# A change to a kernel

A Trainium2 kernel in Tile. Each change is traced through the code before it is run; then its result is given, and at the end why.

## The inputs

From the reference program:

~~~python
D_MODEL = 1024
BATCH = 1
SEQ = 512
DEPTH = 1
N_MEM = 256
D_MIX = D_MODEL
HEAD_DIM = 64
RET_WIDTH = D_MIX // 2
RWKV_WIDTH = D_MIX - RET_WIDTH
RET_HEADS = RET_WIDTH // HEAD_DIM
RWKV_HEADS = RWKV_WIDTH // HEAD_DIM
RET_CHUNK = 128
ROPE_BASE = 10000.0
DECAY_LORA = 64
AAA_LORA = 64
GATE_LORA = 160
RET_PROJ = 4 * RET_WIDTH
RWKV_PROJ = 3 * RWKV_WIDTH + DECAY_LORA + AAA_LORA + GATE_LORA
D_IN_PROJ = RET_PROJ + RWKV_PROJ
XATTN_HEADS = 4
XATTN_HEAD_DIM = D_MODEL // XATTN_HEADS
D_FF = 4 * D_MODEL
RMS_EPS = 1e-6
GN_EPS_RET = 1e-5
GN_EPS_RWKV = 64e-5
N_MIXERS = 4
N_HEADS_TOTAL = D_MODEL // HEAD_DIM
HPM = N_HEADS_TOTAL // N_MIXERS
GW = HPM * HEAD_DIM
MIX_WIDTH = GW * N_MIXERS
DIFF_QK_DIM = HEAD_DIM // 2
D_FF_2 = 2816
CONV_WIDTH = 3
NUM_BUCKETS = 32
MAX_EXACT = NUM_BUCKETS // 2
MAX_DISTANCE = 128
N_BIAS_HEADS = 2 * HPM
Q_BLOCK = 128
CMP_LEN = 32
CMP_STRIDE = 16
SEL_LEN = 64
N_SEL = 16
WINDOW = 512
FORCED_SCORE = 1.0e4
NEG = -1.0e30
EPS = 1e-6
def setup_inputs(seed=0):
    out = dict(first_inputs(seed))
    for name, value in second_inputs(seed + 1).items():
        if name != "x":
            out[name + "_2"] = value
    return out
def setup_inputs(seed=0):
    import zlib
    import numpy as np
    out = dict(_drawn_inputs(seed))
    spreads = {}
    factors = {'ret_gn_w': 2.909,
     'ret_gn_b': 6.914,
     'rwkv_w_up': 8.0,
     'rwkv_a0': 3.73,
     'rwkv_a_up': 3.728,
     'rwkv_k_k': 3.344,
     'rwkv_k_a': 2.977,
     'rwkv_gn_w': 3.242,
     'rwkv_gn_b': 8.0,
     'norm_xattn': 8.0,
     'norm_mem': 7.541,
     'norm_mix_g_2': 8.0,
     'norm_ffn_g_2': 8.0,
     'diff_qnorm_g_2': 8.0,
     'diff_knorm_g_2': 8.0,
     'diff_lambda_2': 24.256,
     'diff_subln_g_2': 41.865,
     'fox_qnorm_g_2': 8.0,
     'fox_knorm_g_2': 8.0,
     'fox_b_f_2': 36.571,
     'nsa_qnorm_g_2': 8.0,
     'nsa_knorm_g_2': 8.0,
     'ffn_conv_b_2': 23.691,
     'nsa_pe_2': 3.518}
    for name, (base, spread) in spreads.items():
        noise = np.random.default_rng([zlib.crc32(name.encode()), seed]).standard_normal(out[name].shape)
        drawn = base * np.exp(spread * noise) if base else spread * noise
        out[name] = __import__('jax').numpy.asarray(drawn.astype(out[name].dtype))
    for name, factor in factors.items():
        out[name] = (out[name] * factor).astype(out[name].dtype)
    return out
~~~

## The kernel

This version passes the check below. Parts that the changes do not touch are left out, as marked.

~~~python
import itertools
import math
from contextlib import ExitStack
import numpy as np
import concourse.bass as bass
import concourse.tile as tile
from concourse import mybir
F32 = mybir.dt.float32
F32R = mybir.dt.float32r
I32 = mybir.dt.int32
AF = mybir.ActivationFunctionType
OP = mybir.AluOpType
AX = mybir.AxisListType
PSUM = bass.MemoryType.PSUM
DRAM = bass.MemoryType.DRAM
S = 512
D = 1024
NT = 4
KT = 8
MEM = 256
FF = 4096
FF2 = 2816
EPS = 1e-6
LNEXP, SILU, SIGM = "natural_log_exp_and_others", "silu_and_others", "sigmoid_and_others"
SETS = {AF.Ln: (LNEXP,), AF.Exp: (LNEXP,), AF.Silu: (SILU,), AF.Sin: (SILU,), AF.Sigmoid: (SIGM,), AF.Tanh: (SIGM, SILU)}
NE = 10
PEND = 1
FI = (0, 1, 3, 4, 9, 12, 15, 17, 19, 22, 23, 24, 25, 27, 30, 32)
LA = 2
RAW2 = 1
MID = 2
ADB = 2
# ... lines 33 to 40 stand in the diff
BP = (0, 1, 2, 3)
KAPPA = math.exp(-0.5)
OFFS = 32.0 * KAPPA
SH_PERM = np.concatenate([np.arange(64) + 64 * h for j in range(4) for h in (2 * j + 1, 2 * j)])
def _cols(v):
    v = np.asarray(v).reshape(-1)
    n = -(-v.size // 128)
    out = np.zeros(n * 128, v.dtype)
    out[:v.size] = v
    return out.reshape(n, 128).T
def _rows(a):
    a = np.asarray(a)
    out = np.zeros((128, a.shape[1]), a.dtype)
    out[:a.shape[0]] = a
    return out
def _bucket(dist):
    n = np.maximum(dist, 0)
    f = np.float32
    large = 16 + (np.log(np.maximum(n, 1).astype(f) / f(16)) / f(math.log(128 / 16)) * f(16)).astype(np.int32)
    return np.where(n < 16, n, np.minimum(large, 31))
def _tables(x):
    f = np.float32
    sh = SH_PERM
    half = np.arange(128) // 64
    s, t = np.arange(128)[:, None], np.arange(128)[None]
    tm = {"norm_mix": _cols(x["norm_mix"])}
    t0, tr, t1, t2, tb = {}, {}, {}, {}, {}
    t0["ident"] = np.eye(128, dtype=f)
    t0["ones"] = np.ones((128, 128), f)
    t0["omean"] = np.full((128, 128), 1.0 / D, f)
    t0["bones"] = (half[:, None] == half[None]).astype(f)
    t0["sel32"] = np.tile(np.eye(32, dtype=f), (4, 1))
    for n in ("norm_mem", "norm_xattn", "norm_mlp", "norm_final", "norm_mix_g_2", "norm_ffn_g_2", "ada_b_2", "c_2"):
# ... lines 74 to 81 stand in the diff
    i = np.arange(128, dtype=np.float64)
    gq, gc = np.zeros((128, 4, 128)), np.zeros((128, 4))
    for h in range(8):
        r = slice(64 * (h % 2), 64 * (h % 2) + 64)
        gq[r, h // 2] = np.exp(log_g[h] * (i + 1.0))
        gc[r, h // 2] = np.exp(128.0 * log_g[h])
    tr["gq"] = gq.reshape(128, 512).astype(f)
    tr["gk"] = (np.exp(-log_g[None] * (i[:, None] + 1.0)) / 8.0).astype(f)
    tr["gc"] = gc.astype(f)
    tr["inv"] = np.broadcast_to((10000.0 ** (-np.arange(32, dtype=f) / 32)).astype(f), (128, 32))
    t1["id2"] = np.concatenate([np.eye(64), np.eye(64)]).astype(f)
    for n in ("ret_gn_w", "ret_gn_b"):
        tr[n] = _cols(x[n])
    for n in ("rwkv_gn_w", "rwkv_gn_b"):
        t1[n] = _cols(x[n])
    mu = np.asarray(x["rwkv_mu"])[0]
    t1["mu_r"] = _cols(mu[:512][sh])
    t1["mu_k"] = _cols(mu[512:1024][sh])
    t1["mu_v"] = _cols(mu[1024:1536])
    t1["mu_l"] = _cols(mu[1536:1664])
    t1["mu_g"] = _cols(mu[1664:1824])
    for n in ("w0", "a0", "k_k", "k_a"):
        t1[n] = _cols(np.asarray(x["rwkv_" + n])[0][sh])
    t1["r_k"] = _cols(np.asarray(x["rwkv_r_k"]).reshape(-1)[sh])
    t1["waup"] = np.concatenate([np.asarray(x["rwkv_w_up"])[0][:, sh], np.asarray(x["rwkv_a_up"])[0][:, sh]])
    g = np.asarray(x["rwkv_g_up"])[0]
    t1["gup0"] = g[:128]
    t1["gup1"] = _rows(g[128:])
    quarter = np.arange(128) // 32
    t2["bmean32"] = ((quarter[:, None] == quarter[None]) / 32.0).astype(f)
    d = s - np.arange(512)[None] + 384
    t2["neg"] = np.where(d < 0, f(-1e30), f(0))
    t2["negs"] = np.where(d <= 0, f(-1e30), f(0))
    dist = np.arange(512)
    tb["onehot"] = _rows((np.arange(32)[:, None] == _bucket(dist)[None]).astype(f))
# ... lines 117 to 119 left out
    t2["nsel"] = _rows(nsel.reshape(4, 512))
    t2["cvalid"] = (np.arange(128)[:, None] >= 31).astype(f)
    rep = lambda v, n: np.tile(np.asarray(v).reshape(-1), n)[:, None]
    t2["dq"], t2["dk"] = rep(x["diff_qnorm_g_2"], 4), rep(x["diff_knorm_g_2"], 4)
    t2["sub"] = rep(x["diff_subln_g_2"], 2)
    t2["fq"], t2["fk"] = rep(x["fox_qnorm_g_2"], 2), rep(x["fox_knorm_g_2"], 2)
    t2["nq"] = rep(x["nsa_qnorm_g_2"], 2)
    nk = np.asarray(x["nsa_knorm_g_2"])[0]
    t2["nkc"] = rep(nk[0], 2)
    t2["nsw"] = np.concatenate([nk[1], nk[2]])[:, None]
    t2["bf"] = _cols(x["fox_b_f_2"])
    t2["lam"] = np.broadcast_to(np.asarray(x["diff_lambda_2"]).reshape(1, 128), (128, 128))
    tb["rel"] = _rows(np.asarray(x["rel_bias_2"]))
    t2["pe"] = np.asarray(x["nsa_pe_2"])[0].transpose(0, 2, 1).reshape(128, 32)
    cw = np.asarray(x["ffn_conv_w_2"])[0]
    for i in range(3):
        t2[f"cw{i}"] = _cols(cw[i])
    t2["cb"] = _cols(x["ffn_conv_b_2"])
    return t0, tr, t1, t2, tb, tm
# ... lines 139 to 143 left out
def _weights(x):
    out = []
    def add(w, cols, rows=None):
# ... lines 147 to 149 left out
    sl = lambda o, n=256: slice(o, o + n)
# ... lines 151 to 215 left out
class _Program:
# ... lines 217 to 243 left out
        return self.tc.tile_pool(name="ps", bufs=1, space=PSUM, reuse_waits="tile")
    def bank(self, tag):
        return self.ps.tile([128, 512], F32, tag=tag, bufs=self.pbufs[tag], name=tag)
    def mmps(self):
        return self.bank("mm")
    def axps(self):
        return self.bank("ax")
    def act(self, out, in_, func=AF.Copy, **k):
        want = SETS.get(func)
        if want is None:
            return self.nc.scalar.activation(out=out, in_=in_, func=func, **k)
        if self.aset not in want:
            self.aset = want[0]
            load = self.nc.scalar.preload_act_table_set(self.aset).ins
            for x in self.aseg:
                self.after(load, x)
            self.aload, self.aseg = load, []
        i = self.nc.scalar.activation(out=out, in_=in_, func=func, **k)
        self.after(i.ins, self.aload)
        self.aseg.append(i.ins)
        return i
# ... lines 265 to 267 left out
    def tt(self, out, a, b, op, eng=None):
        return (eng or self.nc.vector).tensor_tensor(out, a, b, op=op)
# ... lines 270 to 275 left out
    def mm(self, out, lhsT, rhs, start, stop, **k):
        return self.nc.tensor.matmul(out, lhsT, rhs, start=start, stop=stop, **k)
    def tr(self, out, in_):
        n = in_.shape[0]
        return self.nc.tensor.transpose(out, in_, self.c["ident"][:n, :n])
    def split(self, hi, lo, src):
        self.act(hi, src)
        self.tt(lo, src, hi.bitcast(F32), OP.subtract)
    def half(self, src, n, i):
        t = self.wp.tile([128, 1024], F32, tag="wraw", bufs=2, name="wraw")[:, :n]
        return t, src[:, i * n:(i + 1) * n]
    def halves(self, src):
        out = []
        for i in range(2):
            t, s = self.half(src, src.shape[1] // 2, i)
# ... lines 291 to 293 left out
    def fetch(self, nk, ncol, between=None):
        nc = self.nc
        n = nk * ncol
        src = self.a["weights"][self.woff:self.woff + 128 * n].rearrange("(p c) -> p c", p=128)
        self.woff += 128 * n
        hi, lo = [self.wp.tile([128, 2048], F32R, tag=t, name=t)[:, :n] for t in ("whi", "wlo")]
        for i in range(2):
            r, s = self.half(src, n // 2, i)
            for z in range(2 if between else 1):
                m = n // 4 if between else n // 2
                c = slice(z * m, (z + 1) * m)
                d = slice(i * n // 2 + z * m, i * n // 2 + (z + 1) * m)
# ... lines 306 to 319 left out
    def gemm_t(self, acts, evac, n=512, base=0, kmajor=False, ks=None, sh=None, tag="mm", mid=None):
# ... lines 321 to 324 left out
        cols = [slice(m * 128, m * 128 + 128) for m in range(ncol // 128)]
        if kmajor:
            bias = [()] * len(cols)
            if sh is not None:
# ... lines 329 to 336 left out
                for m, c in enumerate(cols):
                    self.tr(pc[:, 2 * m:2 * m + 2], row[:, c])
# ... lines 339 to 370 left out
    def gemm_n(self, acts, evac, nt=NT, kmajor=False, tag="mm"):
        nk, ncol, hi, lo = self.chunk()
        ah, al = acts
        tok = lambda t: slice(128 * t, 128 * t + 128)
        if kmajor:
            ps = [self.axps()[:, :ncol] for _ in range(nt)]
            for k in range(nk):
                for t, o in enumerate(ps):
                    self.mm3(o, ah(k)[:, tok(t)], al(k)[:, tok(t)], hi[:, k], lo[:, k], k == 0, k == nk - 1)
            def drain(fn=evac):
                for t, o in enumerate(ps):
                    fn(t, 1, o.unsqueeze(1))
            return drain() if evac else drain
        out = []
        for g in range(0, nt, 2):
            ps = self.bank(tag)
            for i in range(2):
                t = tok(g + i)
# ... lines 389 to 409 left out
    def first_norm(self, GA, p1, pr, xp):
# ... lines 411 to 432 left out
        for n, t in zip("cs", tabs):
            v = pr.tile([128, NT, 2, 32], F32, name="scaled" + n)
            self.tt(v.rearrange("p t z e -> p t (z e)"), t.rearrange("p t z e -> p t (z e)"),
                    rc.unsqueeze(2).broadcast_to([128, NT, 64]), OP.mult)
# ... lines 437 to 448 left out
    def rope_tables(self, pr, rp):
# ... lines 450 to 455 left out
        self.tt(ang, pf.unsqueeze(2).broadcast_to([128, NT, 32]),
                self.c["inv"].unsqueeze(1).broadcast_to([128, NT, 32]), OP.mult)
# ... lines 458 to 494 left out
    def ret_half(self, u, acts, rt, tabs, rc=None, finish=None, drain=None):
        nc, c = self.nc, self.c
        cosd, sins = tabs
        qN = rt.tile([128, NT, 256], F32, tag="qN", name="qN")
        kN = rt.tile([128, NT, 256], F32, tag="kN", name="kN")
        vN = rt.tile([128, NT, 256], F32, tag="vN", name="vN")
        sg = rt.tile([128, 2, S], F32, tag="sg", name="sg")
        def rope(dst, scale):
            def evac(t0, n, ps):
                t = slice(t0, t0 + n)
                p4 = ps.rearrange("p i (h e) -> p i h e", e=64)
                t1 = rt.tile([128, 2, 4, 64], F32, tag="rope1", bufs=2, name="rope1")[:, :n]
                t2 = rt.tile([128, 2, 4, 2, 32], F32, tag="rope2", bufs=2, name="rope2")[:, :n]
                cs = cosd[:, t].rearrange("p i z e -> p i (z e)").unsqueeze(2).broadcast_to([128, n, 4, 64])
                self.tt(t1, p4, cs, OP.mult)
                for z in range(2):
                    sn = sins[:, t, z].unsqueeze(2).broadcast_to([128, n, 4, 32])
                    src = ps.rearrange("p i (h z e) -> p i h z e", z=2, e=32)[:, :, :, 1 - z]
                    self.tt(t2[:, :, :, z], src, sn, OP.mult)
                o = dst[:, t].rearrange("p i (h e) -> p i h e", e=64)
                t2f = t2.rearrange("p i h z e -> p i h (z e)")
                if scale is None:
                    self.tt(o, t1, t2f, OP.add, nc.gpsimd)
                else:
                    self.tt(t1, t1, t2f, OP.add, nc.gpsimd)
                    self.tt(o, t1, scale.broadcast_to([128, n, 4, 64]), OP.mult, nc.gpsimd)
            return evac
        def ev_v(t0, n, ps):
            if rc is None:
                self.act(vN[:, t0:t0 + n], ps)
                return
            for i in range(n):
                self.act(vN[:, t0 + i], ps[:, i], AF.Copy, scale=rc[:, t0 + i:t0 + i + 1])
        gk = c["gk"][:, 4 * u:4 * u + 4].unsqueeze(1).unsqueeze(3)
        if drain:
            drain[0](rope(qN, None))
            drain[1](rope(kN, gk))
        else:
            self.gemm_n(acts, rope(qN, None))
            self.gemm_n(acts, rope(kN, gk))
# ... lines 535 to 546 left out
        for t in range(3):
            for j in range(2):
                for h in range(2):
                    f = slice(128 * j + 64 * h, 128 * j + 64 * h + 64)
                    self.mm(kv[64 * h:64 * h + 64, t, j], kN[:, t, f], vN[:, t, f], True, True)
        R = rt.tile([128, 3, 2, 64], F32, tag="R", name="R")
        gc = c["gc"][:, 2 * u:2 * u + 2].unsqueeze(2).broadcast_to([128, 2, 64])
# ... lines 554 to 557 left out
        for j in range(2):
            jj = 2 * u + j
            f = slice(128 * j, 128 * j + 128)
            qT = rt.tile([128, S], F32, tag="qT", bufs=2, name="qT")
            kT = rt.tile([128, S], F32, tag="kT", bufs=2, name="kT")
            pq = self.axps()
            for t in range(NT):
                self.tr(pq[:, 128 * t:128 * t + 128], qN[:, t, f])
            gq = c["gq"][:, 128 * jj:128 * jj + 128].unsqueeze(1).broadcast_to([128, 4, 128])
            self.tt(qT.rearrange("p (t i) -> p t i", t=4), pq.rearrange("p (t i) -> p t i", t=4), gq, OP.mult)
            pk = self.axps()
            for t in range(NT):
                self.tr(pk[:, 128 * t:128 * t + 128], kN[:, t, f])
            self.act(kT, pk)
            sT = rt.tile([128, 2, NT, 128], F32, tag="sT", bufs=1, name="sT")
            for h in range(2):
                r = slice(64 * h, 64 * h + 64)
                sp = self.axps().rearrange("p (t i) -> p t i", t=NT)
                for t in range(NT):
                    tok = slice(128 * t, 128 * t + 128)
                    self.mm(sp[:, t], kT[r, tok], qT[r, tok], True, True)
                cm = c["causal"].unsqueeze(1).broadcast_to([128, 4, 128])
                self.tt(sT[:, h], sp, cm, OP.mult)
            yp = self.axps()
            for t in range(NT):
                tok = slice(128 * t, 128 * t + 128)
                for h in range(2):
                    r = slice(64 * h, 64 * h + 64)
                    self.mm(yp[r, tok], vN[:, t, 128 * j + 64 * h:128 * j + 64 * h + 64], sT[:, h, t], True, t == 0)
                    if t:
                        self.mm(yp[r, tok], R[r, t - 1, j], qT[r, tok], False, True)
            y = rt.tile([128, S], F32, tag="y", bufs=2, name="y")
            self.act(y, yp)
            z = self.group_norm(rt, y, 1e-5, self.hgw[:, jj:jj + 1], self.p["ret_gn_b"][:, jj:jj + 1])
# ... lines 592 to 606 left out
    def t2(self, name):
        return self.rw.tile([128, S], F32, tag="t2", bufs=self.n2, name=name)
    def tv(self, name):
        return self.rw.tile([128, S], F32, tag="tv", bufs=4, name=name)
    def t4(self, name):
        return self.rw.tile([128, 2 * S], F32, tag="t4", bufs=self.n4, name=name)
# ... lines 613 to 617 left out
    def rwkv(self, acts, GA, p1, pers, rw):
        self.p1, self.rw, self.pers = p1, rw, pers
        self.n2, self.n4 = N2, N4
# ... lines 621 to 640 left out
        for op in ORDER.split():
            if op[0] == "m":
                for _ in range(int(op[1])):
# ... lines 644 to 650 left out
            elif op[0] == "b":
                self.rwkv_b(int(op[1]))
            else:
                gens = [self.rwkv_c(int(q), st[int(q)], gl, yw) for q in op[1:]]
                while gens:
                    gens = [g for g in gens if next(g, 0)]
        for k in range(4):
            self.split(y[0][:, 4 + k], y[1][:, 4 + k], yw[k])
        return y, o, [self.gemm_t(self.acts_of(y), None, base=4 * i, ks=[4, 5, 6, 7], kmajor=True, tag=t) for i, t in enumerate(HOLD)]
    def rwkv_lora(self, acts):
        nc, p, p1 = self.nc, self.p, self.p1
        wa = p1.tile([128, S], F32, tag="wa", name="wa")
        gl = [p1.tile([128, S], F32, tag=f"gl{i}", name=f"gl{i}") for i in range(2)]
        def ev(m, ps):
            if m == 0:
                self.shift(wa, ps, "mu_l", 0)
                self.act(wa[0:64], wa[0:64], AF.Tanh)
            else:
                self.shift(gl[m - 1], ps, "mu_g", m - 1)
                self.act(gl[m - 1], gl[m - 1], AF.Sigmoid)
        self.gemm_t(acts, ev)
        self.gemm_t(acts, ev, base=2)
        both = p1.tile([128, 4128], F32, tag="lo16", name="sgwa")
        sall = both[:, :2080].rearrange("p (j c i) -> p j c i", j=4, i=65)
        aall = both[:, 2080:].rearrange("p (j s) -> p j s", s=S)
        nc.gpsimd.memset(sall[:, :, :, 0:1], 0.0)
        for j in range(4):
            f = slice(128 * j, 128 * j + 128)
            pw = self.axps()
            self.mm(pw, p["waup"][0:64, f], wa[0:64], True, True)
            self.act(sall[:, j, :, 1:], pw.rearrange("p (c i) -> p c i", i=64), AF.Sigmoid, bias=p["w0"][:, j:j + 1])
            pa = self.axps()
# ... lines 683 to 696 stand in the diff
        col = slice(j, j + 1)
        r, k = self.t2("r"), self.t2("k")
        self.gemm_t(acts, lambda m, ps: self.shift(r if m == 0 else k, ps, "mu_r" if m == 0 else "mu_k", j))
        if j % 2 == 0:
            for m in range(2):
                vs[j + m] = self.tv("v")
            self.gemm_t(acts, lambda m, ps: self.shift(vs[j + m], ps, "mu_v", j + m))
        v = vs[j]
        yield
        flat = sgw.rearrange("p c i -> p (c i)")
        nc.vector.tensor_tensor_scan(flat, c["reset"], flat, 0.0, OP.mult, OP.add)
        Pt = self.rw.tile([128, 8, 65], F32, tag="Pt", name="Pt")
        self.act(Pt, sgw, AF.Exp, scale=-KAPPA, bias=self.const(OFFS))
        Q = sgw[:, :, 1:]
        ch = lambda t: t.rearrange("p (c i) -> p c i", i=64)
        self.act(Q, Q, AF.Exp, scale=KAPPA, bias=self.const(-OFFS))
        pc = p1.tile([128, 8], F32, name=f"pc{j}")
        self.ts(pc, Pt[:, :, 64], math.exp(-OFFS))
        sq = self.t2("sq")
        self.act(sq, k, AF.Square, scale=p["k_k"][:, col])
        ss = self.axps()
        self.mm(ss, c["bones"], sq, True, True)
        rn = sq
        self.ts(rn, ss, 1e-24, None, OP.max)
        self.act(rn, rn, AF.Ln, scale=2.0 ** 30)
        self.act(rn, rn, AF.Exp, scale=-0.5, bias=self.const(15.0 * math.log(2.0)))
        kk = self.t2("kk")
        self.tt(kk, rn, rn, OP.mult)
        self.stt(kk, ss, 1e-24, kk, OP.max, OP.mult)
        self.stt(rn, kk, 3.0, rn, OP.subtract, OP.mult)
# ... lines 727 to 744 stand in the diff
        self.tt(yb[:, 1], v, bo, OP.mult)
        R = self.pers.tile([128, NT, 4, 64], F32, name=f"R{j}")
        bN = self.pers.tile([128, NT, 128], F32, name=f"bN{j}")
# ... lines 748 to 781 stand in the diff
            w = slice(64 * z, 64 * z + 64)
            for t in range(NT):
                for h in range(2):
# ... lines 785 to 799 stand in the diff
        nc = self.nc
        U = self.rw.tile([128, 2 * S], F32, tag="U", bufs=NU, name="U").rearrange("p (s t) -> p s t", s=32)
        N = self.rw.tile([128, 8, 32], F32, tag="subN", name="subN")
        src = self.tsc[j].rearrange("u b s t -> (u b) (s t)")
        for q in range(4):
            r = slice(32 * q, 32 * q + 32)
            nc.gpsimd.dma_start(U[r].rearrange("p s t -> p (s t)"), src)
        nc.gpsimd.memset(N, 0.0)
        for q in range(4):
            r = slice(32 * q, 32 * q + 32)
            nc.gpsimd.memset(N[r].rearrange("p c t -> p (c t)")[:, q:256:36], 1.0)
        for s in range(31):
            n, w = s // 4 + 1, 31 - s
            v = self.rw.tile([128, 256], F32, tag="subt", bufs=2, name="subt")[:, :n * w]
            v = v.rearrange("p (c t) -> p c t", t=w)
            eng = nc.gpsimd if j in BP else nc.vector
            self.tt(v, N[:, 0:n, s:s + 1].broadcast_to([128, n, w]),
                    U[:, s:s + 1, s + 1:32].broadcast_to([128, n, w]), OP.mult, eng)
            o = N[:, 0:n, s + 1:32]
            self.tt(o, o, v, OP.add, eng)
        dst = self.nsc[j].rearrange("u b (c q) t -> q (u b) c t", q=4)
        for q in range(4):
            nc.gpsimd.dma_start(dst[q], N[32 * q:32 * q + 32])
# ... lines 823 to 833 stand in the diff
        def blocks(M, src, dst, fin):
            for g in range(2):
                ps = self.axps().rearrange("p (t f) -> p t f", t=2)
                for t in range(2):
                    for h in range(2):
                        for z in range(2):
                            q = slice(64 * z + src, 64 * z + src + 32)
                            self.mm(ps[64 * z + dst:64 * z + dst + 32, t, 128 * h:128 * h + 128],
                                    M[q, 4 * h + 2 * g + t], Wf[q, 2 * g + t, 128 * h:128 * h + 128], True, True)
                for z in range(2):
                    q = slice(64 * z + dst, 64 * z + dst + 32)
                    fin(z, Wf[q, 2 * g:2 * g + 2], ps[q])
        def copy(z, o, ps):
            if z:
                nc.vector.tensor_copy(o, ps)
            else:
                self.act(o, ps)
        blocks(D, 0, 0, copy)
        yield 1
        blocks(to, 0, 32, lambda z, o, ps: self.tt(o, o, ps, OP.add))
        yield 1
        blocks(D, 32, 32, copy)
        yield 1
        FT = self.t2("FT").rearrange("p (z t e) -> p z t e", z=2, t=NT)
        Hs = self.t2("Hs").rearrange("p (z t e) -> p z t e", z=2, t=NT)
        pcv = pc.rearrange("p (t z) -> p z t", z=2)
        id2 = c["id2"].unsqueeze(1).broadcast_to([128, NT, 64])
        for z in range(2):
            w = slice(64 * z, 64 * z + 64)
            pf = self.axps()[:, :256].rearrange("p (t e) -> p t e", t=NT)
            for t in range(NT):
                for h in range(2):
                    self.mm(pf[64 * h:64 * h + 64, t], W[w, t, 3 * h], bN[w, t, 64 * h:64 * h + 64], True, True)
            self.tt(FT[:, z], pf, id2, OP.add)
            ph = self.axps()[:, :256].rearrange("p (t e) -> p t e", t=NT)
            for t in range(NT):
                for h in range(2):
                    self.mm(ph[64 * h:64 * h + 64, t], bN[w, t, 64 * h:64 * h + 64], W[w, t, 1 + h], True, True)
# ... lines 872 to 884 stand in the diff
        yield 1
        Sx = self.t2("Sx").rearrange("p (n e) -> p n e", n=8)
        yi = self.axps()
        for n in range(1, 8):
            t, z = divmod(n - 1, 2)
            if n == 1:
                nc.vector.tensor_copy(Sx[:, 1], Hs[:, 0, 0])
            else:
                ps = self.axps()
                for h in range(2):
                    r = slice(64 * h, 64 * h + 64)
                    self.mm(ps[r, :64], FT[r, z, t], Sx[r, n - 1], True, True)
                self.stt(Sx[:, n], ps[:, :64], pc[:, n - 1:n], Hs[:, z, t], OP.mult, OP.add)
            for h in range(2):
                r = slice(64 * h, 64 * h + 64)
                self.mm(yi[64 - 64 * h:128 - 64 * h, 64 * n:64 * n + 64], Sx[r, n], rt[r, 64 * n:64 * n + 64], True, True)
            yield 1
        y = yb[:, 0]
        self.tt(y[:, 64:], y[:, 64:], yi[:, 64:], OP.add)
        z = self.group_norm(None, y, 64e-5, self.hgw[:, j:j + 1], p["rwkv_gn_b"][:, j:j + 1], self.t2)
        self.tt(z, z, yb[:, 1], OP.add)
        pg = self.axps()
        f = slice(128 * j, 128 * j + 128)
        self.mm(pg, p["gup0"][:, f], gl[0], True, False)
        self.mm(pg, p["gup1"][:, f], gl[1], False, True)
        yw[j] = self.tv("yw")
        self.tt(yw[j], z, pg, OP.mult)
    def mem_kv(self, GA):
        nc = self.nc
        x = self.rw.tile([128, KT, MEM], F32, name="mx")
        nc.scalar.dma_start(x, self.a["memT"].rearrange("p (k s) -> p k s", s=MEM))
        yield
        acc, sq, y, r = [t[:, z * MEM:(z + 1) * MEM] for t in (self.t2("macc"), self.t2("mr")) for z in range(2)]
        for k in range(KT):
            self.act(sq if k else acc, x[:, k], AF.Square)
# ... lines 920 to 928 left out
        yield
# ... lines 930 to 935 left out
        yield
# ... lines 937 to 940 left out
        for i in range(4):
            self.gemm_t(acts, ev_k, n=MEM, base=2 * i)
            yield
        vv = self.kvs[:, KT * MEM:].rearrange("p (t e) -> p t e", t=2)
        for i in range(4):
# ... lines 946 to 950 left out
            yield
# ... lines 952 to 956 left out
    def sumsq(self, pool, acc, k, src, scale=None, tag="sq", eng=None):
        kw = {} if scale is None else dict(scale=scale)
        if k == 0:
            self.act(acc, src, AF.Square, **kw)
        else:
            sq = pool.tile([128, S], F32, tag=tag, bufs=2, name=tag)
            self.act(sq, src, AF.Square, **kw)
            self.tt(acc, acc, sq, OP.add, eng or self.nc.gpsimd)
    def split_scaled(self, hi, lo, src, scale):
        self.act(hi, src, AF.Copy, scale=scale)
        self.stt(lo, src, scale, hi.bitcast(F32), OP.mult, OP.subtract)
# ... lines 968 to 978 left out
    def xattn(self, GA, GB, GC, xp, qp, X, h, acc):
        nc, c = self.nc, self.c
        kv = tuple(GC.tile([128, 4096], F32R, tag="GC" + z, name="GC" + z) for z in "hl")
        def reload(i):
            for z, raw in enumerate(self.halves(self.kvs[:, 2048 * i:2048 * i + 2048])):
                g = slice(2048 * i + 1024 * z, 2048 * i + 1024 * z + 1024)
                self.split(kv[0][:, g], kv[1][:, g], raw)
        kk = [t[:, :2048].rearrange("p (k s) -> p k s", s=MEM) for t in kv]
# ... lines 987 to 1006 left out
        def scores(hd, q):
            P = qp.tile([128, NT, MEM], F32, tag="xP", bufs=XPB, name="xP")
            for g in range(2):
                sp = self.axps().rearrange("p (t s) -> p t s", t=2)
                for t in range(2):
                    tok = slice(128 * (2 * g + t), 128 * (2 * g + t) + 128)
                    for e in range(2):
                        self.mm3(sp[:, t], q[0][:, e, tok], q[1][:, e, tok], kk[0][:, 2 * hd + e], kk[1][:, 2 * hd + e],
# ... lines 1015 to 1027 left out
        def values(hd, P):
            PT = [qp.tile([128, 2, S], F32R, tag="PT" + z, bufs=1, name="PT" + z) for z in "hl"]
            for m in range(2):
                pt = self.axps()
                for t in range(NT):
                    self.tr(pt[:, 128 * t:128 * t + 128], P[:, t, 128 * m:128 * m + 128])
                self.act(PT[0][:, m], pt)
                self.tt(PT[1][:, m], pt, PT[0][:, m].bitcast(F32), OP.subtract)
            for e in range(2):
                po = self.axps()
                f = slice(256 * hd + 128 * e, 256 * hd + 128 * e + 128)
# ... lines 1039 to 1102 left out
    def ada_step(self, ap, g, k):
# ... lines 1104 to 1106 left out
        src = self.a["ada"][2048 * 128 * (8 * g + k):2048 * 128 * (8 * g + k + 1)].rearrange("(p c) -> p c", p=128)
        for z in range(2):
            h = ap.tile([128, 1024], F32, tag="adw", bufs=ADB, name="adw")
            getattr(self.nc, ADQ).dma_start(h, src[:, 1024 * z:1024 * z + 1024])
# ... lines 1111 to 1115 left out
        if k == KT - 1:
# ... lines 1117 to 1125 left out
            sl = slice(16 * g, 16 * g + 16)
# ... lines 1127 to 1161 left out
        ps = self.axps()
# ... lines 1163 to 1169 left out
    def bias_tile(self, t, h):
        src = self.bsc
        ap = bass.AP(src.tensor, src.offset + 640 * h, [[1, 128], [1, 512]])
# ... lines 1173 to 1221 left out
    def weighted(self, pool, po, i, items):
        nc = self.nc
        PT = []
        for z, (P, row, v) in enumerate(items):
            pt = self.bank("pt")
            if v is None:
                self.tr(pt[0:32, 0:128], P)
                t = pool.tile([32, 128], F32, tag="PTs", bufs=2, name="PTs")
                self.act(t, pt[0:32, 0:128])
            else:
                n = 128 * (i + 1)
                for j in range(i + 1):
                    self.tr(pt[:, 128 * j:128 * j + 128], P[:, 128 * j:128 * j + 128])
# ... lines 1235 to 1240 left out
        blk = slice(128 * i, 128 * i + 128)
# ... lines 1242 to 1245 left out
        for z in range(0, len(items), 2):
            grp = list(range(z, min(z + 2, len(items))))
# ... lines 1248 to 1260 left out
    def block2_attn(self, drain, comb, x2, reload, qa):
# ... lines 1262 to 1271 left out
        def qk_chunk(n, d, gain, scale=None, drain=None):
            ts = []
            def run(kmajor=False):
                pool = qa if n == "q" else ap
                ts.extend(pool.tile([128, S], F32, tag=f"{n}{m}", bufs=2, name=f"{n}{m}") for m in range(2))
                def ev(m, ps):
                    if d:
                        self.qk_norm(qa, ps, d, gain, [(ts[m], slice(0, 128))])
# ... lines 1280 to 1294 left out
        def rows(hh, z=None):
            return slice(64 * hh, 64 * hh + 64) if z is None else slice(64 * hh + 32 * z, 64 * hh + 32 * z + 32)
# ... lines 1297 to 1299 left out
        h, ap, op, ol, fill = yield
# ... lines 1301 to 1307 left out
        def nk_run():
            def ev(m, ps):
                if m == 0:
# ... lines 1311 to 1313 left out
                    for z in range(2):
                        for e in range(2):
                            v = x[rows(z), e:]
                            src = bass.AP(v.tensor, v.offset, [list(v.ap[0]), [2, 16], [16, 31]])
                            pe = p["pe"][rows(z), e::2].unsqueeze(2).broadcast_to([64, 16, 31])
                            self.tt(kcx[rows(e), z, :, 0:31], src, pe, OP.add)
                else:
                    self.qk_norm(qa, ps, 64, g["nsw"], [
                        (ks2[0:64], slice(0, 64)), (ks2[64:128], slice(0, 64)),
                        (kw2[0:64], slice(64, 128)), (kw2[64:128], slice(64, 128))])
# ... lines 1324 to 1328 left out
        def rest_chunk():
            dv.append(ap.tile([128, NT, 256], F32, tag="v", bufs=2, name="v"))
            halves = [self.chunk() for _ in range(2)]
            for t in range(NT):
                ps = self.mmps()[:, :400]
                for k in range(KT):
                    _, _, hi, lo = halves[k // 4]
                    tok = slice(128 * t, 128 * t + 128)
                    self.mm3(ps, acts[0](k)[:, tok], acts[1](k)[:, tok], hi[:, k % 4], lo[:, k % 4], k == 0, k == KT - 1)
# ... lines 1338 to 1384 left out
        def n_units():
            vs, vw = heads_of(rest, 0)(0), heads_of(rest, 64)(0)
            for m in range(2):
                st = {}
                for i in range(NT):
                    def s1(m=m, i=i, st=st):
# ... lines 1391 to 1402 left out
                        gv = gate[:, i].rearrange("p (b h) -> p b h", b=3)[:, :, 2 * m:2 * m + 2]
                        fac = [lambda sm: self.tt(sm[:, 0:6].rearrange("p (b h) -> p b h", b=3),
                                                  sm[:, 0:6].rearrange("p (b h) -> p b h", b=3), gv, OP.mult)]
                        if i == 0:
                            fac.append(lambda sm: self.tt(sm[:, 0:2], sm[:, 0:2], c["cvalid"].broadcast_to([128, 2]), OP.mult))
# ... lines 1408 to 1411 left out
                    def s2(m=m, i=i, st=st):
# ... lines 1413 to 1415 left out
                        full = lambda e: bass.AP(e.tensor, e.offset, [list(e.ap[0]), [1, 32]])
# ... lines 1417 to 1421 left out
                    yield s1, s2
        dk, dk_run = qk_chunk("k", 32, g["dk"])
        db = {}
        def d_units():
            db["t"] = bias_set(0)
            for m in range(2):
                st = {}
                for i in range(NT):
# ... lines 1430 to 1442 left out
                    def s2(m=m, i=i, st=st):
# ... lines 1444 to 1448 left out
                        if i == NT - 1:
                            self.qk_norm(qa, st["po"], 64, g["sub"], [(o[:, m], slice(0, 128))])
                    yield s1, s2
# ... lines 1452 to 1456 left out
        def f_setup():
# ... lines 1458 to 1467 left out
            nc.vector.tensor_tensor_scan(cum, c["ones"][0:4, 0:1].broadcast_to([4, S]), fl, 0.0, OP.mult, OP.add)
            pq = self.axps()
            for t in range(NT):
                self.tr(pq[:, 4 * t:4 * t + 4], cum[:, 128 * t:128 * t + 128])
            self.act(cq.rearrange("p t h -> p (t h)"), pq[:, :16])
        def f_units():
            for m in range(2):
                st = {}
                for i in range(NT):
# ... lines 1477 to 1502 left out
                    yield s1, s2
        sv, sv_run = v_chunk()
        def s_units():
            for m in range(2):
                st = {}
                for i in range(NT):
                    def s1(m=m, i=i, st=st):
                        n = 128 * (i + 1)
                        E = []
                        for hh in range(2):
# ... lines 1513 to 1521 left out
                            nc.vector.tensor_tensor_scan(a[:, ::-1], c["ones"][:, 0:1].broadcast_to([128, n]),
# ... lines 1523 to 1535 left out
                    yield s1, s2
# ... lines 1537 to 1560 left out
        yield
# ... lines 1562 to 1579 left out
                        else:
                            self.tt(x[:, 2:], ps, r, OP.mult)
                            self.act(x[:, 2:], x[:, 2:], AF.Identity, bias=b)
                        t = fp.tile([128, S], F32, tag="ft", bufs=2, name="ft")
                        self.ts(t, x[:, 0:S], p["cw0"][:, f:f + 1], p["cb"][:, f:f + 1])
                        self.stt(t, x[:, 1:S + 1], p["cw1"][:, f:f + 1], t, OP.mult, OP.add)
                        self.stt(t, x[:, 2:S + 2], p["cw2"][:, f:f + 1], t, OP.mult, OP.add)
                        self.act(t, t, AF.Silu)
                        st["t"] = t
                    else:
                        t = st["t"]
                        if b is None:
                            self.tt(t, t, ps, OP.mult)
                        else:
                            v = fp.tile([128, S], F32, tag="ft", bufs=2, name="fv")
                            self.tt(v, ps, r, OP.mult)
                            self.stt(t, v, b, t, OP.add, OP.mult)
                        self.split(u[0][:, i], u[1][:, i], t)
                if f < RAW2:
                    drain[f](ev)
                else:
                    self.gemm_t(acts, ev, kmajor=f == RAW2)
                f += 1
            gt = self.mods(5)
            def ev2(m, ps):
                x = X[:, m]
                self.stt(x, ps, gt[:, m:m + 1], x, OP.mult, OP.add)
                if g == 2:
                    nc.sync.dma_start(out[:, m * S:(m + 1) * S], x)
            for i in range(4):
                self.gemm_t(self.acts_of(u), ev2, base=2 * i)
    def run(self, plan, out):
        nc, tc = self.nc, self.tc
# ... lines 1613 to 1619 stand in the diff
        left = lambda n: tc.tile_pool(name=n, bufs=1, reuse_waits="tile")
        x3 = lambda ap: ap.rearrange("p (k s) -> p k s", s=S)
        pps = ExitStack()
        self.ps = pps.enter_context(self.psum(mm=3, ax=5))
        ga, xs = ExitStack(), ExitStack()
        GA = ga.enter_context(left("GA"))
        with right("p1") as p1:
            with right("pr") as pr:
                with right("xin") as xp, right("ret") as rt:
                    acts, tabs, scaled, rc, finish, drain = self.first_norm(GA, p1, pr, xp)
                    self.hgw = pr.tile([128, 4], F32, name="hgwr")
                    self.ts(self.hgw, self.p["ret_gn_w"], -0.5)
                    acts = self.ret_half(0, acts, rt, scaled, rc, finish, drain)
                    self.load_tables(p1, 2)
                    self.ret_half(1, acts, rt, tabs)
            self.hgw = p1.tile([128, 4], F32, name="hgw")
            self.ts(self.hgw, self.p["rwkv_gn_w"], -0.5)
            with right("pers") as pers, right("rw") as rw:
                y, o, drain = self.rwkv(acts, GA, p1, pers, rw)
                self.ada_setup()
            X = xs.enter_context(left("X")).tile([128, KT, S], F32, name="X")
            GB = xs.enter_context(left("GB"))
            xp = xs.enter_context(left("xp"))
            h, acc = self.out_proj(GB, xp, y, o, X, drain)
        gb = ExitStack()
        p2 = gb.enter_context(right("p2"))
        with right("bv") as bp:
            self.bias_tables(bp)
        with right("GC") as GC:
            with right("qp") as qp:
                h, acc = self.xattn(GA, GB, GC, xp, qp, X, h, acc)
            self.load_tables(p2, 3)
            with right("mp") as mp:
# ... lines 1653 to 1660 left out
        self.ps = pps.enter_context(self.psum(mm=2, ax=3, pt=2, po=1))
# ... lines 1662 to 1682 left out
        with left("at") as ap:
# ... lines 1684 to 1735 left out
def kernel(**inputs):
# ... lines 1737 to 1746 left out
    arrays["weights"] = np.concatenate([a.reshape(-1) for a, _ in chunks])
# ... lines 1748 to 1759 left out
    with tile.TileContext(nc) as tc, ExitStack() as ctx:
        _Program(tc, ctx, a, offs).run([p for _, p in chunks], out)
# ... lines 1762 to 1764 left out
~~~

## The check

Each version is built for the chip and then run in the instruction-level simulator with its race detector on. The run must end, and the outputs must be finite and agree with the reference within bounds. A version can fail by a data race, a semaphore race, a deadlock, NaN or inf, wrong values, a read of memory that it has not written, or a refusal by the build. The simulator fills memory that was never written with NaN and refuses most reads of bytes that still belong to an earlier tile. Tile gives a tile its slot at its first write; tiles of one tag take their slots in the order in which the code first writes them, while other ready work may be reordered; a deadlock over slots is found when the kernel is built. The race detector takes semaphore waits and drains, with what follows from them, as order. Queue order serves between TensorE's matmuls and transposes, except in the row-tile case below; on another engine it does not order a compute instruction's write after an earlier compute instruction's read, whatever the distance. It also counts as data races, when nothing orders them, two engines on one PSUM bank and 32-partition quadrant, reads included; two matmuls from different row tiles of one tiling mode into one bank and quadrant; and two Pool instructions in which different Q7 cores both read or both write the same 16 partitions, the cores being counted from each operand's start partition. A wait on an engine's compute instruction covers its earlier compute instructions. Most reads of SBUF or PSUM bytes last written under another tensor's name are refused, padding included.

## Change 1, to the kernel above

~~~diff
--- before.py
+++ after.py
@@ -33,8 +33,8 @@
 ADQ = "scalar"
 HOLD = (("mm", "mm", "mm", "ax"), ("ax", "ax"))
 MID2 = 2
-N2 = 6
-N4 = 5
+N2 = 8
+N4 = 4
 NU = 1
 XPB = 2
 ORDER = "m1 a0 m1 a0 a0 b0 a1 a1 a1 b1 a2 a2 a3 a2 b2 a3 a3 b3 c0 c1 c2 c3 m9 Y"
@@ -74,8 +74,8 @@
         t0[n] = _cols(x[n])
     t0["bmean"] = (t0["bones"] / 64.0).astype(f)
     t1["bswap"] = (half[:, None] != half[None]).astype(f)
-    t1["strict"] = ((s < t) & (s // 64 == t // 64)).astype(f)
-    t1["incl"] = ((s <= t) & (s // 64 == t // 64)).astype(f)
+    t1["strict"] = (s % 64 < t)[:, :64].astype(f)
+    t1["incl"] = (s % 64 <= t)[:, :64].astype(f)
     tr["causal"] = (s <= t).astype(f)
     t1["reset"] = np.broadcast_to((np.arange(520) % 65 > 0).astype(f), (128, 520))
     log_g = np.log(1.0 - 2.0 ** (-5.0 - np.arange(8, dtype=np.float64)))
@@ -683,14 +683,14 @@
             self.mm(pa, p["waup"][64:128, f], wa[64:128], True, True)
             self.act(aall[:, j], pa, AF.Sigmoid, bias=p["a0"][:, j:j + 1])
         return (sall, aall), gl
-    def heads_mm(self, lhs, rhs, mask, out):
-        ps = [self.axps().rearrange("p (t i) -> p t i", t=NT) for _ in range(2)]
+    def heads_mm(self, kb, rhs, mask, out):
         for h in range(2):
+            ps = self.axps().rearrange("p (n i) -> p n i", i=64)
             r = slice(64 * h, 64 * h + 64)
-            for t in range(NT):
-                tok = slice(128 * t, 128 * t + 128)
-                self.mm(ps[h][:, t], lhs[r, tok], rhs[r, tok], True, True)
-            self.tt(out[:, h], ps[h], self.c[mask].unsqueeze(1).broadcast_to([128, NT, 128]), OP.mult)
+            for n in range(8):
+                self.mm(ps[:, n], kb[r, 128 * n:128 * n + 128], rhs[r, 64 * n:64 * n + 64], True, True)
+            o = out[:, 4 * h:4 * h + 4].rearrange("p u z i -> p (u z) i")
+            self.tt(o, ps, self.c[mask].unsqueeze(1).broadcast_to([128, 8, 64]), OP.mult)
     def rwkv_a(self, j, acts, lo, vs):
         nc, c, p, p1 = self.nc, self.c, self.p, self.p1
         sgw, aa = lo[0][:, j], lo[1][:, j]
@@ -727,18 +727,20 @@
         self.stt(kk, k, self.hkk[:, col], rn, OP.mult, OP.mult)
         at = self.t2("at")
         self.tt(ch(at), ch(kk), Pt[:, :, 0:64], OP.mult)
-        br = self.t4("br").rearrange("p (b s) -> p b s", s=S)
-        bh, rt = br[:, 0], br[:, 1]
+        kb = self.t4("kb")
+        kh, bh = [bass.AP(kb.tensor, kb.offset + 64 * w, [list(kb.ap[0]), [256, NT], [192 - 128 * w, 2], [1, 64]])
+                  for w in range(2)]
+        rt = self.t2("rt")
+        cz = lambda t: t.rearrange("p (t z) i -> p t z i", z=2)
         self.stt(kk, kk, -1.0, aa, OP.mult, OP.mult)
-        self.tt(ch(bh), ch(kk), Q, OP.mult)
+        self.tt(bh, cz(ch(kk)), cz(Q), OP.mult)
         kp = self.t2("kp")
         self.ts(kp, aa, p["k_a"][:, col], self.omu["k_a"][:, col])
         self.tt(kp, k, kp, OP.mult)
         self.tt(ch(rt), ch(r), Pt[:, :, 1:65], OP.mult)
         yb = self.t4("yb").rearrange("p (b s) -> p b s", s=S)
         self.stt(yb[:, 1], r, p["r_k"][:, col], kp, OP.mult, OP.mult)
-        kh = kp
-        self.tt(ch(kh), ch(kp), Q, OP.mult)
+        self.tt(kh, cz(ch(kp)), cz(Q), OP.mult)
         yield
         bo = self.axps()
         self.mm(bo, c["bswap"], yb[:, 1], True, True)
@@ -748,34 +750,39 @@
         to = self.pers.tile([128, 8, 32], F32, name=f"to{j}")
         kN = self.t2("kN").rearrange("p (t f) -> p t f", t=NT)
         vN = self.t2("vN").rearrange("p (t f) -> p t f", t=NT)
-        h4 = lambda t: t.rearrange("p (h t i) -> p h t i", h=2, t=NT)
+        u4 = lambda t: t.rearrange("p (u z i) -> p u z i", z=2, i=64)
+        swap = lambda z: slice(64 - 64 * z, 128 - 64 * z)
+        same = lambda z: slice(64 * z, 64 * z + 64)
         def trans(src, dst):
             ps = self.axps().rearrange("p (t f) -> p t f", t=NT)
             for t in range(NT):
-                self.tr(ps[:, t], src[:, 128 * t:128 * t + 128])
+                self.tr(ps[:, t], src(t))
             dst(ps)
-        tb = self.t4("tb")
-        self.heads_mm(bh, at, "strict", h4(tb))
-        tu = tb.rearrange("p (u i) -> p u i", u=8)
-        for b in range(4):
-            q = slice(32 * b, 32 * b + 32)
-            nc.sync.dma_start(self.tsc[j, :, b].rearrange("u s t -> s u t"), tu[q, :, 32 * b:32 * b + 32])
+        tok = lambda x: (lambda t: x[:, 128 * t:128 * t + 128])
+        tb = u4(self.t4("tb"))
+        self.heads_mm(kb, at, "strict", tb)
         for z in range(2):
-            q = slice(64 * z, 64 * z + 32)
-            self.act(to[q], tu[q, :, 64 * z + 32:64 * z + 64])
-        trans(v, lambda ps: self.act(vN, ps))
-        gm = h4(self.t4("gm"))
-        self.heads_mm(kh, at, "strict", gm)
+            for b in range(2):
+                q = slice(64 - 64 * z + 32 * b, 96 - 64 * z + 32 * b)
+                nc.sync.dma_start(self.tsc[j, :, 2 * z + b].rearrange("u s t -> s u t"),
+                                  tb[q, :, z, 32 * b:32 * b + 32])
+            self.act(to[64 * z:64 * z + 32], tb[64 - 64 * z:96 - 64 * z, :, z, 32:64])
+        trans(tok(v), lambda ps: self.act(vN, ps))
         gv = self.axps().rearrange("p (t f) -> p t f", t=NT)
         for t in range(NT):
             for h in range(2):
-                self.mm(gv[:, t, 64 * h:64 * h + 64], gm[:, h, t], vN[:, t, 64 - 64 * h:128 - 64 * h], True, True)
+                for z in range(2):
+                    self.mm(gv[same(z), t, 64 * h:64 * h + 64], tb[same(z), 4 * h + t, z],
+                            vN[same(z), t, 64 - 64 * h:128 - 64 * h], True, True)
         self.act(R[:, :, 1:3].rearrange("p t z e -> p t (z e)"), gv)
-        trans(at, lambda ps: self.act(
+        trans(tok(at), lambda ps: self.act(
             R.rearrange("p t z e -> p t (z e)")[:, :, 0:256].rearrange("p t (z e) -> p t z e", e=64)[:, :, 0:4:3],
             ps.rearrange("p t (z e) -> p t z e", e=64)))
-        trans(bh, lambda ps: self.act(bN, ps))
-        trans(kh, lambda ps: self.act(kN, ps))
+        for z in range(2):
+            def place(ps, z=z):
+                self.act(bN[same(z)], ps[swap(z)])
+                self.act(kN[same(z)], ps[same(z)])
+            trans(lambda t, z=z: kb[:, 256 * t + 128 * z:256 * t + 128 * z + 128], place)
         h2 = self.pers.tile([128, 2, NT, 64], F32, name=f"h2{j}")
         for z in range(2):
             ps = self.axps()[:, :256].rearrange("p (t e) -> p t e", t=NT)
@@ -785,15 +792,19 @@
                     self.mm(ps[64 * h:64 * h + 64, t], kN[w, t, 64 * h:64 * h + 64],
                             vN[w, t, 64 - 64 * h:128 - 64 * h], True, True)
             self.act(h2[:, z], ps)
-        qk = h4(self.t4("qk"))
-        self.heads_mm(kh, rt, "incl", qk)
+        qk = u4(self.t4("qk"))
+        self.heads_mm(kb, rt, "incl", qk)
         yq = self.axps()
         for t in range(NT):
             for h in range(2):
-                self.mm(yq[64 - 64 * h:128 - 64 * h, 128 * t:128 * t + 128],
-                        vN[:, t, 64 - 64 * h:128 - 64 * h], qk[:, h, t], True, True)
+                for z in range(2):
+                    n = 128 * t + 64 * z
+                    self.mm(yq[swap(h), n:n + 64], vN[same(z), t, 64 - 64 * h:128 - 64 * h], qk[same(z), 4 * h + t, z],
+                            True, True)
         self.act(yb[:, 0], yq)
-        nc.sync.dma_start(self.brs[j], br)
+        nc.sync.dma_start(self.rts[j], rt)
+        for z in range(2):
+            nc.sync.dma_start(self.qbs[j, same(z)], qk[swap(z), :, z])
         nc.sync.dma_start(self.ybs[j], yb)
         yield dict(R=R, bN=bN, h2=h2, pc=pc, to=to)
     def rwkv_b(self, j):
@@ -823,11 +834,12 @@
     def rwkv_c(self, j, st, gl, yw):
         nc, c, p = self.nc, self.c, self.p
         W, bN, h2, pc, to = st["R"], st["bN"], st["h2"], st["pc"], st["to"]
-        br = self.t4("cbr").rearrange("p (b s) -> p b s", s=S)
+        rt = self.t2("crt")
+        Qb = self.t2("Qb").rearrange("p (u i) -> p u i", i=64)
         yb = self.t4("cyb").rearrange("p (b s) -> p b s", s=S)
-        nc.sync.dma_start(br, self.brs[j])
+        nc.sync.dma_start(rt, self.rts[j])
+        nc.sync.dma_start(Qb, self.qbs[j])
         nc.sync.dma_start(yb, self.ybs[j])
-        bh, rt = br[:, 0], br[:, 1]
         D = self.rw.tile([128, 8, 32], F32, tag="D", bufs=2, name="D")
         nc.gpsimd.dma_start(D, self.nsc[j].rearrange("u b s t -> (b s) u t"))
         Wf = W.rearrange("p t z e -> p t (z e)")
@@ -872,13 +884,13 @@
             self.tt(Hs[:, z], h2[:, z], ph, OP.add)
             self.tt(Hs[:, z], Hs[:, z], pcv[:, z].unsqueeze(2).broadcast_to([128, NT, 64]), OP.mult)
         yield 1
-        Qb = self.t4("Qb").rearrange("p (h t i) -> p h t i", h=2, t=NT)
-        self.heads_mm(bh, rt, "incl", Qb)
-        yield 1
         for h in range(2):
             pe = self.axps()
             for t in range(NT):
-                self.mm(pe[:, 128 * t:128 * t + 128], Wf[:, t, 128 * h:128 * h + 128], Qb[:, h, t], True, True)
+                for z in range(2):
+                    w = slice(64 * z, 64 * z + 64)
+                    n = 128 * t + 64 * z
+                    self.mm(pe[:, n:n + 64], Wf[w, t, 128 * h:128 * h + 128], Qb[w, 4 * h + t], True, True)
             k, v = slice(64 * h, 64 * h + 64), slice(64 - 64 * h, 128 - 64 * h)
             self.tt(rt[k], rt[k], pe[k], OP.add)
             self.tt(yb[v, 0], yb[v, 0], pe[v], OP.add)
@@ -1613,7 +1625,7 @@
         self.plan = list(plan)
         d = lambda n, s: self.dr.tile(s, F32, name=n)
         self.tsc, self.nsc = d("tsc", [4, 8, 4, 32, 32]), d("nsc", [4, 8, 4, 32, 32])
-        self.brs, self.ybs = d("brs", [4, 128, 2, S]), d("ybs", [4, 128, 2, S])
+        self.rts, self.qbs, self.ybs = d("rts", [4, 128, S]), d("qbs", [4, 128, 8, 64]), d("ybs", [4, 128, 2, S])
         self.kvs, self.xs, self.yrs = d("kvs", [128, 4096]), d("xs", [128, 4096]), d("yrs", [128, 2048])
         self.bsc = d("bsc", [8, 640])
         right = lambda n: tc.tile_pool(name=n, bufs=1, side="right", reuse_waits="tile")
~~~

### Trace

1. Hunks in order.
- Constants: `N2` 6→8 (tag t2, 2 KiB per slot), `N4` 5→4 (tag t4, 4 KiB per slot).
- Tables: `strict` and `incl` become [128,64] masks on `s % 64`.
- `heads_mm`: one `ax` bank per head, eight matmuls with lhsT `kb[r, 128n:128n+128]`, output [128,64]; the masked write goes to `out[:, 4h:4h+4]`.
- `rwkv_a`: `kh` and `bh` become hand-built views of one t4 tile `kb`; `rt` becomes a t2 tile; `kp` is no longer overwritten.
- `rwkv_a`: `tb` layout (u z i); new partition ranges for the `tsc` DMAs and `to`; `gm` removed; `gv` gets a z loop; `bN`/`kN` written by `place`.
- `rwkv_a`: `yq` gets a z loop; DMAs to `rts`, `qbs` replace `brs`.
- `rwkv_c`: loads `crt`, `Qb` (t2) from DRAM.
- `rwkv_c`: `heads_mm` and one `yield` removed; `pe` gets a z loop.
- `run`: DRAM tiles `rts`, `qbs`.

2. Space. t2 grows 2×2 KiB, t4 shrinks 4 KiB: net zero in `rw`. The two masks shrink.

3. Layout of `kb`. For w=0 (`kh`): offset 0, t step 256, z step 192, so columns 256t+0..63 (z=0) and 256t+192..255 (z=1). For w=1 (`bh`): offset 64, z step 64, so 64..127 and 128..191. Each 256 block is [k0, b0, b1, k1]; all 1024 columns are written, last at 768+192+63=1023, inside the row. Chunk n=2t+z reads columns 128n..: z=0 gives [k, b], z=1 gives [b, k]. So k rows land on `same(z)` and b rows on `swap(z)`.

4. `heads_mm`. Output partition p is token p%64 of chunk n, column i is token i of chunk n, so the mask `s % 64 < t` fits both halves. All eight matmuls of one h read partitions `r`, one row tile, into their own bank from `self.axps()` inside the h loop. Each has start and stop set over disjoint columns; nothing accumulates. All 512 columns are written before the `tt`. `(u z)` merges with strides 128 and 64; u=4h+t matches the old `tu` index.

5. `tsc` and `to`. z=0,b=0: q=64..95, which is `swap(0)`, b rows 0..31, columns 0..31, block 0. z=1,b=1: q=32..63, `swap(1)`, rows 32..63, columns 32..63, block 3. `to[0:32]` comes from `tb[64:96,:,0,32:64]` and `to[64:96]` from `tb[0:32,:,1,32:64]`: the upper-right 32×32 blocks as before, moved between quadrant starts on ScalarE. `blocks(to, 0, 32, ...)` reads only 0..31 and 64..95, both written.

6. `place`. Transposing `kb[:, 256t+128z:+128]` puts k tokens on `same(z)` and b tokens on `swap(z)`; `bN[same(z)] ← ps[swap(z)]`, `kN[same(z)] ← ps[same(z)]`. Over z=0,1 both tiles are fully written. Both readers are ScalarE, and the transposes use all 128 rows.

7. `gv`: do two row tiles write one bank and quadrant? z=0 has operands on partitions 0..63, output `gv[0:64]`; z=1 has operands on 64..127, output `gv[64:128]`. Different row tiles, but quadrants 0-1 against 2-3. No shared quadrant, the same shape as `self.mm(ps[r, :64], FT[r, z, t], Sx[r, n - 1], ...)`. Values: lhsT holds k rows × a columns, contracted with v tokens of chunk z; correct.

8. `yq`: the same question. `yq = self.axps()` is one bank for all t, h, z.
- t=0,h=0,z=0: operands `vN[0:64]`, `qk[0:64]`, row tile at 0, 64×64; output `yq[64:128, 0:64]`.
- t=0,h=0,z=1: operands on 64..127, row tile at 64, 64×64; output `yq[64:128, 64:128]`.
- t=3,h=1,z=0/1: outputs `yq[0:64, 384:448]` and `yq[0:64, 448:512]`, again row tiles 0 and 64.
The output partitions depend on h only, the row tile on z only. So consecutive matmuls from different row tiles of the same 64×64 mode write one bank and the same two quadrants. The Trainium skill, "PSUM — Partial Sum Buffer", states that different row tiles cannot access one bank at once, that software must synchronise them, and that disjoint columns of a bank and quadrant still collide. The check gives queue order between TensorE instructions except across row tiles of one tiling mode in one bank and quadrant. Tile gives two TensorE instructions on one bank of one PSUM tile queue order only. The columns are disjoint, so no data dependency joins the pair, and no semaphore or drain stands between them: both operands `vN` and `qk` are complete for h before z=0 issues, and any wait for the h=1 mask `tt` is on VectorE work that does not follow the z=0 matmul of `yq`. The old code contracted over all 128 partitions, one row tile. This is an unordered pair.

9. Does the passing code contain such a pair? In `ret_half`, `yp[r, tok]` takes a 128-row matmul and a 64-row one: different tiling modes, and row tile `r` is tied to quadrants `r`. In `yi`, row tile h goes to `swap(h)` only. `pf`/`ph`/`h2` take a new bank per z. In each printed case a bank and quadrant sees one row tile per mode; `yq` now breaks that.

10. `pe` in `rwkv_c`. One bank per h; z=0 uses rows 0..63 with lhsT [64,128], output `pe[:, 128t:128t+64]` on all 128 partitions; z=1 uses rows 64..127, output `pe[:, 128t+64:128t+128]`. Two row tiles, one bank, all four quadrants, back to back: a second race of the same kind, met later. Values: `qbs[j, same(z)]` gets `qk[swap(z), :, z]`, the b×r block, so `Qb[w, 4h+t]` is right, and `qbs` and `rts` are fully written before the loads.

11. Slots. t2 in `rwkv_a`: r, k, sq, kk, at, rt, kp, kN, vN is nine tiles on eight slots; by the first write of `vN`, r, k, sq, kk and kp have no readers left. Of the `rwkv_a` stages, ORDER interleaves only a2's last with a3's first (r, k): a2 holds at and rt there, then adds vN and kN, at most six live. t4: kb, yb, tb, qk is exactly four slots, and a3 takes t4 only after a2's last stage. `rwkv_c` runs one j at a time: crt, Qb, FT, Hs, Sx on t2 plus the `group_norm` temporaries, whose lines are left out; `Qb` is free after `pe`. `mem_kv` takes macc and mr, with its later use partly left out. The printed lines show no slot cycle.

12. Weighing. Layouts, masks and values trace correctly, and space is unchanged. The `yq` matmuls for z=0 and z=1 write one bank and quadrant pair from different row tiles with nothing ordering them, on every schedule, first in `rwkv_a` for j=0; `pe` repeats the fault in `rwkv_c`. A slot deadlock at build is possible only through unseen lines. The forecast is a data race, a PSUM bank conflict on `yq`.

Verdict before the run: it fails with a data race (chance of passing: 5 in 100).

### Result

The version failed with a data race.

~~~text
PsumBankConflict: PSUM bank conflict (core 0): PE WRITE(ax_1889) and the earlier PE WRITE(ax_1889) both use PSUM bank 1, partitions 64-95, and nothing orders them: the earlier instruction is PE instruction #1163 and engine PE is only synchronized with PE instructions through #1154. PSUM collision: two Tensor Engine matmuls from different row tiles (stationary operands at SBUF partitions 0 and 64, tiling mode 64x64) write the same PSUM bank quadrant (partitions 64-127 and 64-127) without ordering. The PE array runs different row tiles of one tiling mode concurrently; on trn2 this is NRT error 1004 (PSUM_COLLISION) at 4 or more fp32 columns per matmul and silently wrong sums at 1-2 columns.
Prior Instruction I-1890 :  PE Matmult wait:S[DVE_49]>=221 out=[dt.float32@ax_1889_set+32768:[[512, 64], [1, 64]]] in=[dt.float32@qk_1868_set:[[1024, 64], [1, 64]], dt.float32@vN_1775_set+64:[[512, 64], [1, 64]]] start_tensor_calc=True stop_tensor_calc=True tile_size=(64, 64) tile_position=(0, 64) 
Current Instruction I-1891 :  PE Matmult out=[dt.float32@ax_1889_set+32832:[[512, 64], [1, 64]]] in=[dt.float32@qk_1868_set+65600:[[1024, 64], [1, 64]], dt.float32@vN_1775_set+32832:[[512, 64], [1, 64]]] start_tensor_calc=True stop_tensor_calc=True tile_size=(64, 64) tile_position=(64, 64)  update:S[PE_49]+=2
~~~

## Trying a fix

Step 8 found this fault: I-1890 and I-1891 are the z=0 and z=1 `yq` matmuls, row tiles 0 and 64, both into `ax_1889`, bank 1, partitions 64-127. Step 10's `pe` needs the same cure: one bank per z, so each bank sees one row tile.

~~~diff
--- before.py
+++ after.py
@@ -795,12 +795,12 @@
         qk = u4(self.t4("qk"))
         self.heads_mm(kb, rt, "incl", qk)
-        yq = self.axps()
-        for t in range(NT):
-            for h in range(2):
-                for z in range(2):
-                    n = 128 * t + 64 * z
-                    self.mm(yq[swap(h), n:n + 64], vN[same(z), t, 64 - 64 * h:128 - 64 * h], qk[same(z), 4 * h + t, z],
+        yz = yb[:, 0].rearrange("p (t z i) -> p t z i", z=2, i=64)
+        for z in range(2):
+            yq = self.axps()[:, :256].rearrange("p (t i) -> p t i", t=NT)
+            for t in range(NT):
+                for h in range(2):
+                    self.mm(yq[swap(h), t], vN[same(z), t, 64 - 64 * h:128 - 64 * h], qk[same(z), 4 * h + t, z],
                             True, True)
-        self.act(yb[:, 0], yq)
+            self.act(yz[:, :, z], yq)
         nc.sync.dma_start(self.rts[j], rt)
         for z in range(2):
@@ -886,13 +886,14 @@
         yield 1
         for h in range(2):
-            pe = self.axps()
-            for t in range(NT):
-                for z in range(2):
-                    w = slice(64 * z, 64 * z + 64)
-                    n = 128 * t + 64 * z
-                    self.mm(pe[:, n:n + 64], Wf[w, t, 128 * h:128 * h + 128], Qb[w, 4 * h + t], True, True)
             k, v = slice(64 * h, 64 * h + 64), slice(64 - 64 * h, 128 - 64 * h)
-            self.tt(rt[k], rt[k], pe[k], OP.add)
-            self.tt(yb[v, 0], yb[v, 0], pe[v], OP.add)
+            for z in range(2):
+                w = slice(64 * z, 64 * z + 64)
+                pe = self.axps()[:, :256].rearrange("p (t i) -> p t i", t=NT)
+                for t in range(NT):
+                    self.mm(pe[:, t], Wf[w, t, 128 * h:128 * h + 128], Qb[w, 4 * h + t], True, True)
+                ro = rt[k].rearrange("p (t z i) -> p t z i", z=2, i=64)[:, :, z]
+                yo = yb[v, 0].rearrange("p (t z i) -> p t z i", z=2, i=64)[:, :, z]
+                self.tt(ro, ro, pe[k], OP.add)
+                self.tt(yo, yo, pe[v], OP.add)
         yield 1
         Sx = self.t2("Sx").rearrange("p (n e) -> p n e", n=8)
~~~

Each `yq` and `pe` bank now takes matmuls from one row tile, and a reused bank waits for its readers. The z views write every column of `yb[:, 0]` once and add to every needed column of `rt` and `yb`. One more `ax` tile per `rwkv_a` call and two per `rwkv_c` are short-lived among five slots, so a deadlock is unlikely. A value fault hidden behind the race remains the main risk. A pass is expected. Chance of passing: 87 in 100.

The patched version passed the check.

The pass shows that the build accepts the patched code, that no race is left in the run and that the outputs agree with the reference; the patched version was not run on a chip. The patch cures the fault and keeps the change. It gives up single evacuations: `yq` is copied out in two parts, and `pe` takes four half-used banks and eight adds. The `pe` collision was never run alone, so that hunk is not proven necessary. No other printed place needs mending.

## Why change 1 failed

Tile and the check leave two TensorE matmuls from different row tiles of one tiling mode into one bank and quadrant of one PSUM tile with queue order, which does not count there. The message's rule agrees with the Trainium skill, "PSUM — Partial Sum Buffer": software must order such writes to one bank and quadrant, and a collision raises error 1004. That page measured the error at 4 or more fp32 columns per matmul, and these have 64, so the fault is one that a chip can meet. Before the change, each `yq` matmul and each `pe` matmul contracted over all 128 partitions, so there was only one row tile.

The trace in hindsight. The forecast before the run was right. Step 8 decided it with its first pair. The slot doubt of steps 11 and 12 is settled: the kernel built and ran to the race, and the patched version built and ran to the end. Step 7's `gv` loop issued before `yq` without a report and stands unchanged in the patched version. The `pe` race of step 10 was not reached, since the check stopped at `yq`; the patch removes the pair. Step 11 rested on left-out lines for `group_norm` and `mem_kv`; step 9 covered printed matmuls only.

To carry over. When matmuls use less than the full 128 rows, as when a contraction is split into 64-row halves, check which loop index picks the operands' start partition and which picks the PSUM bank and output partitions. If two row tiles of one tiling mode write the same bank and quadrant, even on disjoint columns, queue order is not enough: give each its own PSUM tile, send them to different quadrants as `gv` does, or have a wait order one after the other.
